# A change to a kernel

A Trainium2 kernel in raw Bass. Each change is traced through the code before it is run; then its result is given, and at the end why.

## The inputs

From the reference program:

~~~python
D_MODEL = 1024
BATCH = 1
SEQ = 256
DEPTH = 2
DEC_BATCH = 1
DEC_SEQ = 256
PAST_LEN = 128
HEAD_DIM = 64
N_Q_HEADS = 8
N_KV_HEADS = 2
Q_PER_KV = N_Q_HEADS // N_KV_HEADS
ATTN_WIDTH = N_Q_HEADS * HEAD_DIM
KV_WIDTH = N_KV_HEADS * HEAD_DIM
WINDOW = 128
ATTN_BLOCK = 128
KEY_SPAN = ATTN_BLOCK + 2 * WINDOW
ROPE_THETA = 10000.0
SSD_HEADS = 16
SSD_HEAD_DIM = 64
SSD_WIDTH = SSD_HEADS * SSD_HEAD_DIM
SSD_GROUPS = 2
SSD_HEADS_PER_GROUP = SSD_HEADS // SSD_GROUPS
SSD_STATE = 128
SSD_CONV = 5
SSD_CHUNK = 128
XBC_WIDTH = SSD_WIDTH + 2 * SSD_GROUPS * SSD_STATE
MIX_WIDTH = ATTN_WIDTH + SSD_WIDTH
IN_PROJ_WIDTH = ATTN_WIDTH + 2 * KV_WIDTH + SSD_WIDTH + XBC_WIDTH + 2 * SSD_HEADS
D_FF = 2816
FFN_CONV = 3
DEEPNORM_ALPHA = (2 * DEPTH) ** 0.25
DEEPNORM_BETA = (8 * DEPTH) ** -0.25
EPS = 1e-5
MASK_VALUE = -1e30
kernel_name = "hymba_style_bidir_ssd_swa_encoder"
_drawn_inputs = setup_inputs
def setup_inputs(seed: int = 0) -> dict:
    key = jax.random.key(seed)
    ks = jax.random.split(key, 24)
    f32 = jnp.float32
    nrm = lambda k, shape: jax.random.normal(k, shape, dtype=f32)
    dt0 = jnp.exp(jax.random.uniform(ks[9], (DEPTH, 2, SSD_HEADS), dtype=f32,
                                     minval=math.log(1e-3), maxval=math.log(1e-1)))
    return {
        "x_prompt": nrm(ks[0], (BATCH, SEQ, D_MODEL)),
        "x_sample": nrm(ks[1], (DEC_BATCH, DEC_SEQ, D_MODEL)),
        "ln_in_g": 1.0 + 0.02 * nrm(ks[2], (D_MODEL,)),
        "ln_in_b": 0.02 * nrm(ks[3], (D_MODEL,)),
        "w_in": nrm(ks[4], (DEPTH, D_MODEL, IN_PROJ_WIDTH)) * D_MODEL ** -0.5,
        "attn_sink": 0.5 * nrm(ks[5], (DEPTH, N_Q_HEADS)),
        "ssd_conv_w": nrm(ks[6], (DEPTH, SSD_CONV, XBC_WIDTH)) * SSD_CONV ** -0.5,
        "ssd_conv_b": 0.02 * nrm(ks[7], (DEPTH, XBC_WIDTH)),
        "ssd_a_log": jnp.log(jax.random.uniform(ks[8], (DEPTH, 2, SSD_HEADS), dtype=f32, minval=1.0, maxval=16.0)),
        "ssd_dt_bias": dt0 + jnp.log(-jnp.expm1(-dt0)),
        "ssd_d": 1.0 + 0.02 * nrm(ks[10], (DEPTH, SSD_HEADS)),
        "ssd_norm_g": 1.0 + 0.02 * nrm(ks[11], (DEPTH, SSD_WIDTH)),
        "w_out": nrm(ks[12], (DEPTH, MIX_WIDTH, D_MODEL)) * (MIX_WIDTH ** -0.5 * DEEPNORM_BETA),
        "ln1_g": 1.0 + 0.02 * nrm(ks[13], (DEPTH, D_MODEL)),
        "ln1_b": 0.02 * nrm(ks[14], (DEPTH, D_MODEL)),
        "w_up": nrm(ks[15], (DEPTH, D_MODEL, 2 * D_FF)) * D_MODEL ** -0.5,
        "ffn_conv_w": nrm(ks[16], (DEPTH, FFN_CONV, D_FF)) * FFN_CONV ** -0.5,
        "ffn_conv_b": 0.02 * nrm(ks[17], (DEPTH, D_FF)),
        "w_down": nrm(ks[18], (DEPTH, D_FF, D_MODEL)) * (D_FF ** -0.5 * DEEPNORM_BETA),
        "ln2_g": 1.0 + 0.02 * nrm(ks[19], (DEPTH, D_MODEL)),
        "ln2_b": 0.02 * nrm(ks[20], (DEPTH, D_MODEL)),
    }
def setup_inputs(seed=0):
    import zlib
    import numpy as np
    out = dict(_drawn_inputs(seed))
    spreads = {}
    factors = {'attn_sink': 8.0,
     'ssd_conv_b': 4.431,
     'ssd_d': 8.0,
     'ssd_norm_g': 6.741,
     'ffn_conv_b': 8.0}
    for name, (base, spread) in spreads.items():
        noise = np.random.default_rng([zlib.crc32(name.encode()), seed]).standard_normal(out[name].shape)
        drawn = base * np.exp(spread * noise) if base else spread * noise
        out[name] = __import__('jax').numpy.asarray(drawn.astype(out[name].dtype))
    for name, factor in factors.items():
        out[name] = (out[name] * factor).astype(out[name].dtype)
    return out
~~~

## The kernel

This version passes the check below. Parts that the changes do not touch are left out, as marked.

~~~python
from contextlib import ExitStack
import numpy as np
import concourse.bass as bass
from concourse import mybir
F32 = mybir.dt.float32
F32R = mybir.dt.float32r
ALU = mybir.AluOpType
ACT = mybir.ActivationFunctionType
AX_X = mybir.AxisListType.X
P = 128
DEPTH, D_MODEL, SEQ, NSEQ = 2, 1024, 256, 2
TOK = NSEQ * SEQ
BLK = 128
NBLK = TOK // BLK
HEAD = 64
QPK = 4
SSD_HEADS, SSD_WIDTH, STATE = 16, 1024, 128
HPG = 8
D_FF = 2816
CT = D_MODEL // P
FT = D_FF // P
ALPHA = (2 * DEPTH) ** 0.25
EPS = 1e-5
MASK = -1e30
SCALE = HEAD ** -0.5
U_DT = 0
U_K, U_V, U_Q = 1, 2, 3
U_CONV = 7
N_CONV = 12
U_Z = U_CONV + N_CONV
U_OUT = 27
N_OUT = 12
U_UP = U_OUT + N_OUT
U_DOWN = U_UP + 2 * FT
UNITS = U_DOWN + FT
RING = 3
assert UNITS % RING == 0 and U_UP % RING == 0
TURNS = UNITS // RING
PM = {}
PF = {}
def _columns(table, widths):
    at = 0
    for name, w in widths:
        table[name] = (at, at + w)
        at += w
    return at
PM_W = _columns(PM, [("conv_w", N_CONV * 5), ("conv_b", N_CONV), ("norm_g", CT), ("sink", 8),
                     ("a_log", 32), ("dt_bias", 32), ("d", SSD_HEADS)])
PF_W = _columns(PF, [("conv_w", FT * 3), ("conv_b", FT), ("ln1_g", CT), ("ln1_b", CT),
                     ("ln2_g", CT), ("ln2_b", CT)])
CN = {}
CN_W = _columns(CN, [("ident", P), ("avg", P), ("upper", P), ("lower", P), ("after", P),
                     ("before", P), ("rot", P), ("cos", SEQ), ("sin", SEQ), ("eps", 1),
                     ("ln_g", CT), ("ln_b", CT)])
SEGS = [(t, g, d) for g in range(2) for t in range(NBLK) for d in range(2)]
ATTN = [(t, g) for t in range(NBLK) for g in range(2)]
A0 = 8
SEG_SLOTS = {17: [0], 18: [1, 2], 19: [3], 20: [4, 5], 21: [6, 7], 22: [8, 9], 23: [10], 24: [11, 12],
             25: [13], 26: [14, 15]}
SEG_LAG = 2
def seg_steps(k, ahead=True):
# ... lines 62 to 66 left out
        out += [("SC", k)]
    n = k - SEG_LAG
    if n >= 0:
        m, d = divmod(n, 2)
        out += [("SD", n)]
        out += [("YO", m)] if d == 0 else [("YA", m)]
    return out
def mixer_schedule():
    steps = []
    for n in range(U_OUT):
        i = n - A0
        segs = SEG_SLOTS.get(n, [])
        steps += [("G", n), ("E", n)]
# ... lines 80 to 89 left out
        if n - 1 == U_V:
            steps += [("VT", 0)]
        if n - 1 == U_K:
            steps += [("ROT", 4)]
        if U_Q <= n - 1 < U_Q + 4:
            steps += [("ROT", n - 1 - U_Q)]
        j = n - 1 - U_CONV
        if j in (0, 1) or 4 <= j < N_CONV:
            steps += [("T", j)]
        if j == 4:
            steps += [("CB", 0)]
        if j == 5:
            steps += [("CB", 1)]
        steps += [("S", n + RING)]
        if 0 <= i < 8:
            steps += [("AX", i)]
        steps += [("F", n)]
        if 0 <= i < 8:
            steps += [("AD", i), ("AN", i)]
        if 0 <= i - 1 < 8:
            steps += [("AP", i - 1)]
        if n in (16, 21):
            m = 0 if n == 16 else 4
            steps += [("XD", m), ("XW", m), ("XW", m + 1), ("DS", m), ("XD", m + 1), ("DS", m + 1),
                      ("XW", m + 2), ("XW", m + 3)]
        if n in (19, 24):
            m = 2 if n == 19 else 6
            steps += [("XD", m), ("DS", m), ("XD", m + 1), ("DS", m + 1)]
        if n in (17, 22):
            m = 0 if n == 17 else 4
            steps += [("ST", m), ("ST", m + 1)]
        if n in (18, 23):
            m = 2 if n == 18 else 6
            steps += [("ST", m), ("ST", m + 1)]
# ... lines 124 to 146 left out
SCHED = mixer_schedule()
LINKS = 14 + 5 + 8 + 4 * 8 + 1
def trunk(nc, x_t, units, pm_d, pf_d, cn_d, y_t):
    ctx = ExitStack()
    with ctx:
        def sb(name, shape, dt=F32):
            return ctx.enter_context(nc.sbuf_tensor(name, shape, dt))
        def sem(name):
            return ctx.enter_context(nc.semaphore(name))
# ... lines 156 to 159 left out
        whi = sb("whi", [P, RING, 1024], F32R)
        wlo = sb("wlo", [P, RING, 1024], F32R)
        hhi = sb("hhi", [P, CT, TOK], F32R)
        hlo = sb("hlo", [P, CT, TOK], F32R)
        dt = sb("dt", [P, NBLK, 32])
        la = sb("la", [P, NBLK, 32])
        dec = sb("dec", [P, NBLK, 2, SSD_HEADS])
        dd = sb("dd", [P, NBLK, 2, SSD_HEADS])
        neg_a = sb("neg_a", [P, 32])
        ast = sb("ast", [P, 2, 6, QPK])
        big_i = sb("big_i", [P, P], F32R)
        cut = sb("cut", [P, 2, P], F32R)
        KB = 1024
        arena_h = sb("arena_h", [P, CT * TOK])
        arena = sb("arena", [P, 102 * KB // 4])
        base_h = nc.sbuf_base - 102 * KB - CT * TOK * 4
        base = nc.sbuf_base - 102 * KB
        def at(name, kb, shape, dtype=F32, start=None):
            return nc.alloc_sbuf_tensor_at(name, shape, dtype, offset=(base if start is None else start) + int(kb * KB))
        h = at("h", 0, [P, CT, TOK], start=base_h)
        zs = at("zs", 0, [P, CT, TOK], start=base_h)
        bc = at("bc", 0, [P, 4, TOK])
        ropet = at("ropet", 0, [P, TOK])
# ... lines 183 to 191 left out
        p_t = [at("p_t0", 38, [P, 2, 512]), at("p_t1", 4, [P, 2, 512], start=base_h)]
        cv = at("cv", 8, [P, 2, TOK], start=base_h)
        xsc = at("xsc", 12, [P, 2, TOK], start=base_h)
        ahi = at("ahi", 42, [P, N_OUT, TOK], F32R)
        alo = at("alo", 66, [P, N_OUT, TOK], F32R)
        xs_tm = at("xs_tm", 50, [P, NBLK, SSD_WIDTH])
        cb = at("cb", 74, [P, 2, 8, P])
        xd = at("xd", 82, [P, 2, 2, 512])
        seg_r = [at("seg_r0", 90, [P, HPG, P]), at("seg_r1", 38, [P, HPG, P])]
        sp = at("sp", 90, [P, 8, 128])
        seg_e = [at("seg_e0", 94, [P, HPG, P]), at("seg_e1", 98, [P, HPG, P]), at("seg_e2", 34, [P, HPG, P])]
        sq = at("sq", 0, [P, CT, TOK])
        pair = at("pair", 16, [P, 6, TOK])
        std = at("std", 98, [P, TOK])
        uhi = at("uhi", 0, [P, FT, TOK], F32R)
        ulo = at("ulo", 44, [P, FT, TOK], F32R)
        gcv = at("gcv", 88, [P, TOK])
        gsg = at("gsg", 90, [P, TOK])
        guf = at("guf", 92, [P, TOK])
        ps = ctx.enter_context(nc.psum_tensor("ps", [P, 8, 512], F32))
        def f(view):
            return view.bitcast(F32)
        def cst(name, lo=0, hi=None):
            a, b = CN[name]
            return cn[:, a + lo:(b if hi is None else a + hi)]
        def pmc(name, lo=0, hi=None):
            a, b = PM[name]
            return pm[:, a + lo:(b if hi is None else a + hi)]
# ... lines 220 to 223 left out
        raw_loaded = [sem(f"raw_loaded{k}") for k in range(RING)]
        unit_hi, unit_split, unit_used = sem("unit_hi"), sem("unit_split"), sem("unit_used")
        y_stored = sem("y_stored")
        link = sem("dve_link")
        dt_copied, dt_abs, dt_exp = sem("dt_copied"), sem("dt_abs"), sem("dt_exp")
        dtx_done, la_done, dec_done = sem("dtx_done"), sem("la_done"), sem("dec_done")
        dd_done = sem("dd_done")
        conv_center, conv_taps = sem("conv_center"), sem("conv_taps")
        conv_tanh, silu_done = sem("conv_tanh"), sem("silu_done")
        aux_full, t_evac, cb_done = sem("aux_full"), sem("t_evac"), sem("cb_done")
        proj_copied, rope_sin, rope_done = sem("proj_copied"), sem("rope_sin"), sem("rope_done")
        v_done, tanh_done, zs_done = sem("v_done"), sem("tanh_done"), sem("zs_done")
        xw_done, y_full, st_done, xd_done = sem("xw_done"), sem("y_full"), sem("st_done"), sem("xd_done")
        yd_done, r_done, seg_full = sem("yd_done"), sem("r_done"), sem("seg_full")
        exp_done, w_done, seg_used = sem("exp_done"), sem("w_done"), sem("seg_used")
        yo_done, ya_done, gated = sem("yo_done"), sem("ya_done"), sem("gated")
        as_const, as_full, as_max = sem("as_const"), sem("as_full"), sem("as_max")
        as_exp, as_den, as_norm = sem("as_exp"), sem("as_den"), sem("as_norm")
        pt0_done, pt1_done, ah_done, al_done = sem("pt0_done"), sem("pt1_done"), sem("ah_done"), sem("al_done")
        rms_sq, rms_mm, rms_std = sem("rms_sq"), sem("rms_mm"), sem("rms_std")
        ssd_normed, sh_done, sl_done = sem("ssd_normed"), sem("sh_done"), sem("sl_done")
        h_rebuilt, acc_done, res_done = sem("h_rebuilt"), sem("acc_done"), sem("res_done")
        ln_mean, ln_cent, ln_sq, ln_sqmm = sem("ln_mean"), sem("ln_cent"), sem("ln_sq"), sem("ln_sqmm")
        ln_rstd = sem("ln_rstd")
        pair_sum, pair_sq = sem("pair_sum"), sem("pair_sq")
# ... lines 249 to 254 left out
        aux_counted, y_counted = {}, {}
        def take(use, free, counted, key, releases, counts=True):
            use[key] = len(free)
            free.append(releases)
            if counts:
                counted[key] = len(counted) + 1
        n_t = 0
        for what, i in SCHED:
# ... lines 263 to 272 left out
                aux(("T", i), [(t_evac, 10, n_t)])
            elif what == "VT":
                aux(("VT", 0), [(v_done, 1, 1)])
            elif what == "ROT":
                aux(("ROT", i), [(rope_sin, 5, (i + 1) % 5 + 1)])
            elif what == "AP":
                yy(("AP", i, 0), [(pt0_done, 8, i + 1)])
                yy(("AP", i, 1), [(pt1_done, 8, i + 1)])
            elif what == "AV":
                aux(("AV", i), [(al_done, 8, i + 1)])
            elif what == "RS" and i == 0:
                aux(("RS", 0), [(rms_std, 1, 1)], False)
            elif what == "ST":
                aux(("ST", i), [(st_done, 8, i + 1)])
# ... lines 287 to 292 left out
        AUX_N, Y_N = len(aux_counted), len(y_counted)
        def aux_bank(key):
            return 6 + aux_use[key] % 2
        def y_bank(key):
            return 4 + y_use[key] % 2
        def wait_aux_free(eng, L, key):
            n = aux_use[key] - 2
            if n >= 0:
                for s, per, count in aux_free[n]:
                    eng.wait_ge(s, L * per + count)
        def wait_y_free(eng, L, key):
            n = y_use[key] - 2
            if n >= 0:
                for s, per, count in y_free[n]:
                    eng.wait_ge(s, L * per + count)
        def wait_aux_full(eng, L, key):
            eng.wait_ge(aux_full, L * AUX_N + aux_counted[key])
        def wait_y_full(eng, L, key):
            eng.wait_ge(y_full, L * Y_N + y_counted[key])
        ACC_ORDER = [4, 5, 6, 7, 0, 1, 2, 3]
        MEANS = [0, 1, 3, 2, 4]
        MEANS_AFTER = {4: 0, 6: 1}
        block = ctx.enter_context(nc.Block())
        @block.sync
        def _(sp_eng):
            for k in range(CT // 2):
                c = ACC_ORDER[2 * k]
                sp_eng.dma_start(h[:, c:c + 2, :], x_t[:, c:c + 2, :]).then_inc(x_loaded[c // 2], 16)
            sp_eng.wait_ge(x_loaded[ACC_ORDER[4] // 2], 16)
            for j in range(RING):
                sp_eng.dma_start(raw[:, j, :], units[j]).then_inc(raw_loaded[j], 16)
            with sp_eng.Fori(1, DEPTH * TURNS) as g:
                for j in range(RING):
                    sp_eng.wait_ge(unit_split, g * RING + (j - RING + 1))
                    sp_eng.dma_start(raw[:, j, :], units[g * RING + j]).then_inc(raw_loaded[j], 16)
            for j in range(RING):
                sp_eng.wait_ge(unit_split, (DEPTH * TURNS - 1) * RING + j + 1)
                sp_eng.dma_start(raw[:, j, :], units[j]).then_inc(raw_loaded[j], 16)
            for c in range(CT):
                sp_eng.wait_ge(y_ready, c + 1)
                sp_eng.dma_start(y_t[:, c, :], h[:, c, :]).then_inc(y_stored, 16)
            sp_eng.wait_ge(y_stored, CT * 16)
        @block.gpsimd
        def _(pool):
            def pair_sums(idx, res_count):
                for q in range(3):
                    if res_count is None:
                        pool.wait_ge(x_loaded[ACC_ORDER[2 * q] // 2], 16)
                    else:
                        pool.wait_ge(res_done, res_count + 2 * q + 2)
                    nc.gpsimd.tensor_tensor(pair[:, q, :], h[:, ACC_ORDER[2 * q], :], h[:, ACC_ORDER[2 * q + 1], :],
                                            ALU.add).then_inc(pair_sum, 1)
                for q in range(3):
                    pool.wait_ge(ln_sq, idx * CT + 2 * q + 2)
                    nc.gpsimd.tensor_tensor(pair[:, 3 + q, :], sq[:, 2 * q, :], sq[:, 2 * q + 1, :],
                                            ALU.add).then_inc(pair_sq, 1)
            pool.dma_start(cn[:], cn_d).then_inc(cn_loaded, 16)
            pair_sums(0, None)
            with pool.Fori(0, DEPTH) as L:
                pool.wait_ge(h_ready, (L * 2 + 1) * CT)
                pool.dma_start(pm[:], pm_d[L]).then_inc(pm_loaded, 16)
                pool.dma_start(pf[:], pf_d[L]).then_inc(pf_loaded, 16)
                pool.wait_ge(pm_loaded, L * 16 + 16)
                for what, i in SCHED:
                    if what == "AN":
                        pool.wait_ge(as_den, L * 8 + i + 1)
                        nc.gpsimd.tensor_tensor(sc[i % 2][:], sc[i % 2][:],
                                                ast[:, i % 2, 5, :].unsqueeze(2).broadcast_to((P, QPK, SEQ)),
                                                ALU.mult).then_inc(as_norm, 1)
                    elif what in ("XD", "XW", "DS"):
                        g, t = divmod(i, NBLK)
                        x = xs_tm[:, t, g * 512:(g + 1) * 512].rearrange("p (h c) -> p h c", c=HEAD)
                        scaled = (P, HPG, HEAD)
                        if i in (0, NBLK) and what == "XD":
                            pool.wait_ge(t_evac, L * 10 + 6 + 4 * g)
                            pool.wait_ge(dd_done, L + 1)
                        if what == "XD":
                            if i >= 2:
                                pool.wait_ge(seg_used, L * 16 + 2 * i - 2)
                            for d in range(2):
                                a0 = d * SSD_HEADS + g * HPG
# ... lines 374 to 376 left out
                        elif what == "XW":
                            if i == 0:
                                pool.wait_ge(as_full, L * 8 + 8)
                            if g == 1:
                                wait_aux_full(pool, L, ("ST", i - NBLK))
                            nc.gpsimd.tensor_tensor(xw[:, t, :].rearrange("p (h c) -> p h c", c=HEAD), x,
                                                    dd[:, t, t % 2, g * HPG:(g + 1) * HPG].unsqueeze(2).broadcast_to(scaled),
# ... lines 384 to 401 left out
        def _(act):
            A = nc.scalar.activation
            def split_hi(turn, slot, first=False):
                act.wait_ge(raw_loaded[slot], turn * 16 + 16)
                A(whi[:, slot, :], raw[:, slot, :], ACT.Copy).then_inc(unit_hi, 1)
            def split_next(L, n, more=0):
                act.wait_ge(unit_used, L * UNITS + n + 1 + more * RING)
                split_hi(L * TURNS + (n // RING + 1) + more, n % RING)
            def layer_norm(idx, bet, between=None):
                for c in range(CT):
                    act.wait_ge(ln_cent, idx * CT + c + 1)
                    A(sq[:, c, :], h[:, c, :], ACT.Square).then_inc(ln_sq, 1)
                if between:
                    between()
                act.wait_ge(ln_sqmm, idx + 1)
                A(std[:], ps[:, 5, :], ACT.Sqrt, bias=cst("eps")).then_inc(ln_std, 1)
                for c in range(CT):
                    act.wait_ge(ln_scaled, idx * CT + c + 1)
                    A(hhi[:, c, :], h[:, c, :], ACT.Identity, bias=bet[:, c:c + 1]).then_inc(ln_hi, 1)
# ... lines 421 to 424 left out
            def first_splits():
                for j in range(2):
                    split_hi(0, j)
            layer_norm(0, cst("ln_b"), first_splits)
            split_hi(0, 2)
            with act.Fori(0, DEPTH) as L:
                act.wait_ge(pm_loaded, L * 16 + 16)
                for what, i in SCHED:
# ... lines 433 to 455 left out
                    elif what == "SILU":
                        act.wait_ge(conv_taps, L * 4 * N_CONV + 4 * i + 4)
                        if i == 0:
                            act.wait_ge(rope_done, L * 5 + 5)
# ... lines 460 to 462 left out
                        A(dst, cv[:, i % 2, :], ACT.Tanh, scale=0.5).then_inc(conv_tanh, 1)
                    elif what == "SP":
                        act.wait_ge(dt_abs, L + 1)
                        A(sp[:, 2, :], sp[:, 1, :], ACT.Exp, scale=-1.0).then_inc(dt_exp, 1)
                        A(neg_a[:], pmc("a_log"), ACT.Exp).then_inc(dt_exp, 1)
                    elif what == "SM":
                        wait_aux_full(act, L, ("SM", 0))
                        A(dec[:].rearrange("p t d h -> p (t d h)"), ps[:, aux_bank(("SM", 0)), 0:128],
                          ACT.Exp).then_inc(dec_done, 1)
                    elif what == "T":
                        wait_aux_full(act, L, ("T", i))
                        dst = b_tm[:, :, i * P:(i + 1) * P] if i < 2 else xs_tm[:, :, (i - 4) * P:(i - 3) * P]
                        A(dst, ps[:, aux_bank(("T", i)), :].rearrange("p (t c) -> p t c", c=P),
                          ACT.Copy, scale=0.5).then_inc(t_evac, 1)
                    elif what == "VT":
                        wait_aux_full(act, L, ("VT", 0))
                        A(v_tm[:], ps[:, aux_bank(("VT", 0)), :].rearrange("p (t c) -> p t c", c=P),
                          ACT.Copy).then_inc(v_done, 1)
                    elif what == "ST":
                        t = i % NBLK
                        wait_aux_full(act, L, ("ST", i))
                        if i >= NBLK:
                            wait_y_full(act, L, ("YO", (i - NBLK) ^ 1))
                        A(st[:, t, :], ps[:, aux_bank(("ST", i)), :], ACT.Copy).then_inc(st_done, 1)
                    elif what == "SE":
                        act.wait_ge(seg_full, L * 16 + i + 1)
                        if i >= 3:
                            act.wait_ge(seg_used, L * 16 + i - 2)
                        A(seg_e[i % 3][:].rearrange("p h q -> p (h q)"),
                          ps[:, 2:4, :].rearrange("p b n -> p (b n)"), ACT.Exp).then_inc(exp_done, 1)
                    elif what == "AX":
                        act.wait_ge(as_max, L * 8 + i + 1)
                        if i >= 2:
                            wait_y_full(act, L, ("AP", i - 2, 1))
                        for j in range(QPK):
                            A(sc[i % 2][:, j, :], ps[:, 2 + j // 2, (j % 2) * SEQ:(j % 2 + 1) * SEQ], ACT.Exp, scale=SCALE,
                              bias=ast[:, i % 2, 1, j:j + 1], accum_out=ast[:, i % 2, 3, j:j + 1])
                        A(ast[:, i % 2, 4, :], ast[:, i % 2, 2, :], ACT.Exp).then_inc(as_exp, 1)
                    elif what == "AP":
                        wait_y_full(act, L, ("AP", i, 0))
                        if i >= 2:
                            wait_aux_full(act, L, ("AV", i - 2))
                        A(p_t[i % 2][:, 0, :], ps[:, y_bank(("AP", i, 0)), :], ACT.Copy).then_inc(pt0_done, 1)
                    elif what == "AV":
                        t, g = ATTN[i]
                        rows = slice(g * HEAD, (g + 1) * HEAD)
                        wait_aux_full(act, L, ("AV", i))
                        A(ahi[rows, 0:QPK, t * BLK:(t + 1) * BLK],
                          ps[rows, aux_bank(("AV", i)), :].rearrange("p (j q) -> p j q", q=BLK),
                          ACT.Copy).then_inc(ah_done, 1)
                    elif what == "RS":
                        act.wait_ge(gated, L * 8 + (4 if i < 4 else 8))
# ... lines 515 to 517 left out
                    elif what == "RMS":
                        act.wait_ge(rms_mm, L * CT + CT)
                        A(std[:], ps[:, aux_bank(("RS", 0)), :], ACT.Sqrt, bias=cst("eps")).then_inc(rms_std, 1)
                    elif what == "RN":
                        act.wait_ge(ssd_normed, L * CT + i + 1)
                        A(ahi[:, QPK + i, :], zs[:, i, :], ACT.Copy).then_inc(sh_done, 1)
                split_next(L, U_UP - 1)
                act.wait_ge(pf_loaded, L * 16 + 16)
# ... lines 526 to 554 left out
        def _(pe):
            mm = nc.tensor.matmul
            def three(out, slot, cols, xhi, xlo, start, stop):
                mm(out, whi[:, slot, cols], xhi, start=start, stop=False)
                mm(out, whi[:, slot, cols], xlo, start=False, stop=False)
                return mm(out, wlo[:, slot, cols], xhi, start=False, stop=stop)
            def by_columns(slot, bank):
                for c in range(CT):
                    last = three(ps[:, bank, :], slot, slice(c * P, (c + 1) * P), hhi[:, c, :], hlo[:, c, :],
                                 c == 0, c == CT - 1)
                last.then_inc(unit_used, 1)
            def first_units(norm):
                for c in range(CT):
                    pe.wait_ge(h_ready, norm * CT + c + 1)
                    for k in range(2):
                        last = three(ps[:, k, :], k, slice(c * P, (c + 1) * P), hhi[:, c, :], hlo[:, c, :],
                                     c == 0, c == CT - 1)
                        if c == CT - 1:
                            last.then_inc(unit_used, 1)
# ... lines 574 to 588 left out
            def mean(idx, q, res_count):
                if q < 3:
                    pe.wait_ge(pair_sum, idx * 3 + q + 1)
                    x = pair[:, q, :]
                else:
# ... lines 594 to 600 left out
                    if res_count is not None:
                        pe.wait_ge(res_done, res_count + 2)
                last = mm(ps[:, 4, :], cst("avg"), x, start=(q == MEANS[0]), stop=(q == MEANS[-1]))
                if q == MEANS[-1]:
                    last.then_inc(ln_mean, 1)
            def squares(idx):
                for q in range(5):
                    if q < 3:
                        pe.wait_ge(pair_sq, idx * 3 + q + 1)
                        x = pair[:, 3 + q, :]
                    else:
                        pe.wait_ge(ln_sq, idx * CT + CT - 4 + q)
                        x = sq[:, CT - 5 + q, :]
                    last = mm(ps[:, 5, :], cst("avg"), x, start=(q == 0), stop=(q == 4))
                last.then_inc(ln_sqmm, 1)
            pe.wait_ge(cn_loaded, 16)
            for q in MEANS:
                mean(0, q, None)
            squares(0)
            with pe.Fori(0, DEPTH) as L:
                for what, i in SCHED:
# ... lines 622 to 626 left out
                    elif what == "G" and i < U_OUT:
                        if i == 2:
                            pe.wait_ge(dt_copied, L + 1)
                        elif U_CONV <= i - 2 < U_Z:
                            pe.wait_ge(conv_taps, L * 4 * N_CONV + 4 * (i - 2 - U_CONV) + 4)
                        elif U_K <= i - 2 < U_CONV:
                            pe.wait_ge(proj_copied, L * 6 + i - 2 - U_K + 1)
# ... lines 634 to 693 left out
                    elif what == "ROT":
                        pe.wait_ge(proj_copied, L * 6 + (1 if i == 4 else 3 + i))
                        wait_aux_free(pe, L, (what, i))
                        mm(ps[:, aux_bank((what, i)), :], cst("rot"), qk[:, i, :], start=True,
                           stop=True).then_inc(aux_full, 1)
                    elif what == "ST":
                        g, t = divmod(i, NBLK)
                        pe.wait_ge(xw_done, L * 8 + i + 1)
                        wait_aux_free(pe, L, (what, i))
                        mm(ps[:, aux_bank((what, i)), :], b_tm[:, t, g * STATE:(g + 1) * STATE],
                           xw[:, t, :], start=True, stop=True).then_inc(aux_full, 1)
                    elif what == "YO":
                        g, t = divmod(i, NBLK)
                        pe.wait_ge(st_done, L * 8 + (i ^ 1) + 1)
                        wait_y_free(pe, L, (what, i))
                        mm(ps[:, y_bank((what, i)), :], bc[:, 2 + g, t * BLK:(t + 1) * BLK],
                           st[:, t ^ 1, :], start=True, stop=True).then_inc(y_full, 1)
                    elif what == "SB":
                        t, g, d = SEGS[i]
                        pe.wait_ge(r_done, L * 16 + i + 1)
                        if i >= 1:
                            pe.wait_ge(exp_done, L * 16 + i)
                        else:
                            pe.wait_ge(as_exp, L * 8 + 8)
                        for n in range(2):
                            last = mm(ps[:, 2 + n, :], cst("after" if d == 0 else "before"),
                                      seg_r[i % 2][:, 4 * n:4 * n + 4, :].rearrange("p h q -> p (h q)"), start=True, stop=True)
                        last.then_inc(seg_full, 1)
                    elif what == "SD":
                        t, g, d = SEGS[i]
                        m = i // 2
                        pe.wait_ge(xd_done, L * 16 + 2 * m + 2)
                        pe.wait_ge(w_done, L * 16 + i + 1)
# ... lines 727 to 771 left out
                                last = nc.tensor.transpose(ps[:, y_bank((what, i, kt)), j * BLK:(j + 1) * BLK],
                                                           sc[i % 2][:, j, kt * P:(kt + 1) * P], ident)
                            last.then_inc(y_full, 1)
                    elif what == "AV":
                        t, g = ATTN[i]
                        pe.wait_ge(v_done, L + 1)
                        pe.wait_ge(pt0_done, L * 8 + i + 1)
                        pe.wait_ge(pt1_done, L * 8 + i + 1)
                        wait_aux_free(pe, L, (what, i))
                        for kt in range(2):
                            last = mm(ps[g * HEAD:(g + 1) * HEAD, aux_bank((what, i)), :],
                                      v_tm[:, (t // 2) * 2 + kt, g * HEAD:(g + 1) * HEAD], p_t[i % 2][:, kt, :],
                                      start=(kt == 0), stop=(kt == 1))
                        last.then_inc(aux_full, 1)
# ... lines 786 to 794 left out
                def glu(I, p):
                    k = I * RING + p
                    pe.wait_ge(glu_done, L * FT + k + 1)
                    for half in range(2):
                        n = U_UP + 2 * p + half
                        pe.wait_ge(unit_split, L * UNITS + I * 2 * RING + (n + 1))
                        by_columns(n % RING, 2 * (p % RING) + half)
# ... lines 802 to 804 left out
                def down(k, n, start=False, residuals=None):
                    pe.wait_ge(unit_split, L * UNITS + k + (U_DOWN + 1))
                    pe.wait_ge(glu_ready, L * FT + k + 1)
                    if start:
                        pe.wait_ge(glu_done, L * FT + FT + RING)
                    if isinstance(k, int):
                        xhi, xlo = uhi[:, k, :], ulo[:, k, :]
                    else:
                        xhi = uhi[:, bass.ds(k, 1), :].rearrange("p a n -> p (a n)")
                        xlo = ulo[:, bass.ds(k, 1), :].rearrange("p a n -> p (a n)")
                    by_rows((U_DOWN + n) % RING, xhi, xlo, start, residuals, norm=L * 2 + 2)
# ... lines 816 to 823 left out
        def _(dve):
            V = nc.vector
            def split_lo(slot, count):
                dve.wait_ge(unit_hi, count)
                V.tensor_tensor(wlo[:, slot, :], raw[:, slot, :], f(whi[:, slot, :]), ALU.subtract).then_inc(unit_split, 1)
            def split_next(L, n, more=0):
                split_lo(n % RING, L * UNITS + (n + RING + 1) + more * RING)
            def residual(L, first, acc, rebuilt):
                for n, c in enumerate(ACC_ORDER):
                    if n < CT - 1:
                        dve.wait_ge(acc_done, acc + n + 1)
                    else:
                        dve.wait_ge(unit_used, first)
                    dve.wait_ge(rebuilt, L * CT + c + 1)
                    V.scalar_tensor_tensor(out=h[:, c, :], in0=h[:, c, :], scalar=ALPHA, in1=ps[:, c, :],
                                           op0=ALU.mult, op1=ALU.add).then_inc(res_done, 1)
            def low(idx, c, bet):
                dve.wait_ge(ln_hi, idx * CT + c + 1)
                V.scalar_tensor_tensor(out=hlo[:, c, :], in0=h[:, c, :], scalar=bet[:, c:c + 1],
                                       in1=f(hhi[:, c, :]), op0=ALU.add, op1=ALU.subtract).then_inc(h_ready, 1)
# ... lines 844 to 860 left out
            def first_splits():
                for j in range(2):
                    split_lo(j, j + 1)
# ... lines 864 to 867 left out
            with dve.Fori(0, DEPTH) as L:
                count = [0]
                def chain(ins):
                    count[0] += 1
                    ins.then_inc(link, 1)
                    dve.wait_ge(link, L * LINKS + count[0])
                dve.wait_ge(pm_loaded, L * 16 + 16)
                for what, i in SCHED:
# ... lines 876 to 904 left out
                    elif what == "SP":
# ... lines 906 to 924 left out
                        chain(V.scalar_tensor_tensor(out=dt[:].rearrange("p t c -> p (t c)"), in0=PL, scalar=2.0,
                                                     in1=MX, op0=ALU.mult, op1=ALU.add))
                        V.scalar_tensor_tensor(out=la[:], in0=dt[:], scalar=-1.0,
                                               in1=neg_a[:].unsqueeze(1).broadcast_to((P, NBLK, 32)),
                                               op0=ALU.mult, op1=ALU.mult).then_inc(la_done, 1)
                    elif what == "SM":
                        dve.wait_ge(dec_done, L + 1)
                        V.tensor_tensor(dd[:].rearrange("p t d h -> p (t d h)"), dt[:].rearrange("p t c -> p (t c)"),
                                        dec[:].rearrange("p t d h -> p (t d h)"), ALU.mult).then_inc(dd_done, 1)
                    elif what == "CB":
                        wait_aux_full(dve, L, (what, i))
                        src = ps[:, aux_bank((what, i)), :].rearrange("p (n q) -> p n q", q=P)
                        for d, m in enumerate(("upper", "lower")):
# ... lines 938 to 940 left out
                    elif what == "ROT":
# ... lines 942 to 946 left out
                        if n:
                            dve.wait_ge(rope_done, L * 5 + n)
                        V.tensor_tensor(tt, r, cst("sin").unsqueeze(1).broadcast_to((P, NSEQ, SEQ)), ALU.mult).then_inc(rope_sin, 1)
                        chain(V.tensor_tensor(x, x, cst("cos").unsqueeze(1).broadcast_to((P, NSEQ, SEQ)), ALU.mult))
                        dve.wait_ge(rope_sin, L * 5 + n + 1)
                        V.tensor_tensor(qk[:, i, :], qk[:, i, :], ropet[:], ALU.add).then_inc(rope_done, 1)
                    elif what == "SA":
                        t, g, d = SEGS[i]
                        if i == 1:
                            wait_aux_full(dve, L, ("AV", 7))
                        if i >= 2:
                            dve.wait_ge(seg_full, L * 16 + i - 1)
                        a0 = d * SSD_HEADS + g * HPG
                        V.tensor_tensor(seg_r[i % 2][:], cst("upper" if d == 0 else "lower").unsqueeze(1).broadcast_to((P, HPG, P)),
                                        la[:, t, a0:a0 + HPG].unsqueeze(2).broadcast_to((P, HPG, P)),
                                        ALU.mult).then_inc(r_done, 1)
                    elif what == "SC":
                        t, g, d = SEGS[i]
                        dve.wait_ge(exp_done, L * 16 + i + 1)
                        if i == 0:
                            dve.wait_ge(cb_done, L * 4 + 4)
# ... lines 968 to 994 left out
                    elif what == "AM":
# ... lines 996 to 1001 left out
                        chain(V.tensor_scalar(minus, top, -1.0, None, ALU.mult))
                        V.tensor_tensor(sink_in, sink, top, ALU.subtract).then_inc(as_max, 1)
                    elif what == "AD":
                        dve.wait_ge(as_exp, L * 8 + i + 1)
                        if i >= 2:
                            dve.wait_ge(as_norm, L * 8 + i - 1)
                        den = ast[:, i % 2, 5, :]
                        chain(V.tensor_tensor(den, ast[:, i % 2, 3, :], ast[:, i % 2, 4, :], ALU.add))
                        V.reciprocal(den, den).then_inc(as_den, 1)
                    elif what == "AP":
                        wait_y_full(dve, L, (what, i, 1))
                        if i >= 2:
                            wait_aux_full(dve, L, ("AV", i - 2))
                        V.tensor_copy(p_t[i % 2][:, 1, :], ps[:, y_bank((what, i, 1)), :]).then_inc(pt1_done, 1)
                    elif what == "AV":
                        t, g = ATTN[i]
                        rows = slice(g * HEAD, (g + 1) * HEAD)
                        dve.wait_ge(ah_done, L * 8 + i + 1)
                        V.tensor_tensor(alo[rows, 0:QPK, t * BLK:(t + 1) * BLK],
                                        ps[rows, aux_bank((what, i)), :].rearrange("p (j q) -> p j q", q=BLK),
                                        f(ahi[rows, 0:QPK, t * BLK:(t + 1) * BLK]), ALU.subtract).then_inc(al_done, 1)
                    elif what == "RMS":
                        dve.wait_ge(rms_std, L + 1)
# ... lines 1025 to 1091 left out
    def by_columns(w):
        n = w.shape[1] // P
        return w.reshape(CT, P, n, P).transpose(2, 1, 0, 3).reshape(n, P, D_MODEL)
    def channels(v):
        return v.reshape(-1, P).T
    def everywhere(v):
        return np.broadcast_to(v.reshape(1, -1), (P, v.size))
# ... lines 1099 to 1134 left out
def kernel(**inputs):
# ... lines 1136 to 1139 left out
    for name, a in lay_out(**{k: np.asarray(v) for k, v in inputs.items()}).items():
        a = np.ascontiguousarray(a)
        arrays[f"in_{name}"] = a
        args.append(nc.dram_tensor(f"in_{name}", a.shape, mybir.dt.from_np(a.dtype), kind="ExternalInput").ap())
    y_t = nc.dram_tensor("out_y", (P, CT, TOK), F32, kind="ExternalOutput").ap()
# ... lines 1145 to 1149 left out
~~~

## The check

Each version is built for the chip and then run in the instruction-level simulator with its race detector on. The run must end, and the outputs must be finite and agree with the reference within bounds. A version can fail by a data race, a semaphore race, a deadlock, NaN or inf, wrong values, a read of memory that it has not written, or a refusal by the build. The simulator fills memory that was never written with NaN and refuses most reads of bytes that still belong to an earlier tile.

## Change 1, to the kernel above

~~~diff
--- before.py
+++ after.py
@@ -70,6 +70,8 @@
         m, d = divmod(n, 2)
         out += [("SD", n)]
         out += [("YO", m)] if d == 0 else [("YA", m)]
+    if k % 2 and 2 <= (k + 1) // 2 < 8:
+        out += [("XD", (k + 1) // 2), ("DS", (k + 1) // 2)]
     return out
 def mixer_schedule():
     steps = []
@@ -93,13 +95,6 @@
             steps += [("ROT", 4)]
         if U_Q <= n - 1 < U_Q + 4:
             steps += [("ROT", n - 1 - U_Q)]
-        j = n - 1 - U_CONV
-        if j in (0, 1) or 4 <= j < N_CONV:
-            steps += [("T", j)]
-        if j == 4:
-            steps += [("CB", 0)]
-        if j == 5:
-            steps += [("CB", 1)]
         steps += [("S", n + RING)]
         if 0 <= i < 8:
             steps += [("AX", i)]
@@ -108,13 +103,18 @@
             steps += [("AD", i), ("AN", i)]
         if 0 <= i - 1 < 8:
             steps += [("AP", i - 1)]
-        if n in (16, 21):
-            m = 0 if n == 16 else 4
-            steps += [("XD", m), ("XW", m), ("XW", m + 1), ("DS", m), ("XD", m + 1), ("DS", m + 1),
-                      ("XW", m + 2), ("XW", m + 3)]
-        if n in (19, 24):
-            m = 2 if n == 19 else 6
-            steps += [("XD", m), ("DS", m), ("XD", m + 1), ("DS", m + 1)]
+        j = n - 1 - U_CONV
+        if j in (0, 1) or 4 <= j < N_CONV:
+            steps += [("T", j)]
+        if j == 4:
+            steps += [("CB", 0)]
+        if j == 5:
+            steps += [("CB", 1)]
+        if n == 16:
+            steps += [("XD", 0), ("XW", 0), ("XW", 1), ("XD", 1), ("DS", 0), ("DS", 1), ("XW", 2), ("XW", 3)]
+        if n in (20, 21):
+            m = 4 if n == 20 else 6
+            steps += [("XW", m), ("XW", m + 1)]
         if n in (17, 22):
             m = 0 if n == 17 else 4
             steps += [("ST", m), ("ST", m + 1)]
@@ -163,6 +163,8 @@
         hlo = sb("hlo", [P, CT, TOK], F32R)
         dt = sb("dt", [P, NBLK, 32])
         la = sb("la", [P, NBLK, 32])
+        la_hi = sb("la_hi", [P, NBLK, 32], F32R)
+        la_lo = sb("la_lo", [P, NBLK, 32], F32R)
         dec = sb("dec", [P, NBLK, 2, SSD_HEADS])
         dd = sb("dd", [P, NBLK, 2, SSD_HEADS])
         neg_a = sb("neg_a", [P, 32])
@@ -170,10 +172,11 @@
         big_i = sb("big_i", [P, P], F32R)
         cut = sb("cut", [P, 2, P], F32R)
         KB = 1024
+        ARENA_KB = 110
         arena_h = sb("arena_h", [P, CT * TOK])
-        arena = sb("arena", [P, 102 * KB // 4])
-        base_h = nc.sbuf_base - 102 * KB - CT * TOK * 4
-        base = nc.sbuf_base - 102 * KB
+        arena = sb("arena", [P, ARENA_KB * KB // 4])
+        base_h = nc.sbuf_base - ARENA_KB * KB - CT * TOK * 4
+        base = nc.sbuf_base - ARENA_KB * KB
         def at(name, kb, shape, dtype=F32, start=None):
             return nc.alloc_sbuf_tensor_at(name, shape, dtype, offset=(base if start is None else start) + int(kb * KB))
         h = at("h", 0, [P, CT, TOK], start=base_h)
@@ -197,11 +200,12 @@
         xs_tm = at("xs_tm", 50, [P, NBLK, SSD_WIDTH])
         cb = at("cb", 74, [P, 2, 8, P])
         xd = at("xd", 82, [P, 2, 2, 512])
-        seg_r = [at("seg_r0", 90, [P, HPG, P]), at("seg_r1", 38, [P, HPG, P])]
+        seg_hi = [at("seg_hi0", 90, [P, HPG, P], F32R), at("seg_hi1", 38, [P, HPG, P], F32R)]
+        seg_lo = [at("seg_lo0", 102, [P, HPG, P], F32R), at("seg_lo1", 106, [P, HPG, P], F32R)]
         sp = at("sp", 90, [P, 8, 128])
         seg_e = [at("seg_e0", 94, [P, HPG, P]), at("seg_e1", 98, [P, HPG, P]), at("seg_e2", 34, [P, HPG, P])]
         sq = at("sq", 0, [P, CT, TOK])
-        pair = at("pair", 16, [P, 6, TOK])
+        pair = at("pair", 16, [P, 5, TOK])
         std = at("std", 98, [P, TOK])
         uhi = at("uhi", 0, [P, FT, TOK], F32R)
         ulo = at("ulo", 44, [P, FT, TOK], F32R)
@@ -227,7 +231,7 @@
         link = sem("dve_link")
         dt_copied, dt_abs, dt_exp = sem("dt_copied"), sem("dt_abs"), sem("dt_exp")
         dtx_done, la_done, dec_done = sem("dtx_done"), sem("la_done"), sem("dec_done")
-        dd_done = sem("dd_done")
+        dd_done, la_high, la_split, r_low = sem("dd_done"), sem("la_high"), sem("la_split"), sem("r_low")
         conv_center, conv_taps = sem("conv_center"), sem("conv_taps")
         conv_tanh, silu_done = sem("conv_tanh"), sem("silu_done")
         aux_full, t_evac, cb_done = sem("aux_full"), sem("t_evac"), sem("cb_done")
@@ -239,7 +243,7 @@
         yo_done, ya_done, gated = sem("yo_done"), sem("ya_done"), sem("gated")
         as_const, as_full, as_max = sem("as_const"), sem("as_full"), sem("as_max")
         as_exp, as_den, as_norm = sem("as_exp"), sem("as_den"), sem("as_norm")
-        pt0_done, pt1_done, ah_done, al_done = sem("pt0_done"), sem("pt1_done"), sem("ah_done"), sem("al_done")
+        pt_done, ah_done, al_done = sem("pt_done"), sem("ah_done"), sem("al_done")
         rms_sq, rms_mm, rms_std = sem("rms_sq"), sem("rms_mm"), sem("rms_std")
         ssd_normed, sh_done, sl_done = sem("ssd_normed"), sem("sh_done"), sem("sl_done")
         h_rebuilt, acc_done, res_done = sem("h_rebuilt"), sem("acc_done"), sem("res_done")
@@ -276,8 +280,8 @@
             elif what == "ROT":
                 aux(("ROT", i), [(rope_sin, 5, (i + 1) % 5 + 1)])
             elif what == "AP":
-                yy(("AP", i, 0), [(pt0_done, 8, i + 1)])
-                yy(("AP", i, 1), [(pt1_done, 8, i + 1)])
+                yy(("AP", i, 0), [(pt_done, 8, i + 1)])
+                yy(("AP", i, 1), [(pt_done, 8, i + 1)])
             elif what == "AV":
                 aux(("AV", i), [(al_done, 8, i + 1)])
             elif what == "RS" and i == 0:
@@ -312,6 +316,7 @@
         ACC_ORDER = [4, 5, 6, 7, 0, 1, 2, 3]
         MEANS = [0, 1, 3, 2, 4]
         MEANS_AFTER = {4: 0, 6: 1}
+        SQUARES = [("tile", 0), ("tile", 1), ("pair", 0), ("pair", 1), ("tile", 6), ("tile", 7)]
         block = ctx.enter_context(nc.Block())
         @block.sync
         def _(sp_eng):
@@ -342,9 +347,9 @@
                         pool.wait_ge(res_done, res_count + 2 * q + 2)
                     nc.gpsimd.tensor_tensor(pair[:, q, :], h[:, ACC_ORDER[2 * q], :], h[:, ACC_ORDER[2 * q + 1], :],
                                             ALU.add).then_inc(pair_sum, 1)
-                for q in range(3):
-                    pool.wait_ge(ln_sq, idx * CT + 2 * q + 2)
-                    nc.gpsimd.tensor_tensor(pair[:, 3 + q, :], sq[:, 2 * q, :], sq[:, 2 * q + 1, :],
+                for q in range(2):
+                    pool.wait_ge(ln_sq, idx * CT + 2 * q + 4)
+                    nc.gpsimd.tensor_tensor(pair[:, 3 + q, :], sq[:, 2 * q + 2, :], sq[:, 2 * q + 3, :],
                                             ALU.add).then_inc(pair_sq, 1)
             pool.dma_start(cn[:], cn_d).then_inc(cn_loaded, 16)
             pair_sums(0, None)
@@ -359,11 +364,22 @@
                         nc.gpsimd.tensor_tensor(sc[i % 2][:], sc[i % 2][:],
                                                 ast[:, i % 2, 5, :].unsqueeze(2).broadcast_to((P, QPK, SEQ)),
                                                 ALU.mult).then_inc(as_norm, 1)
+                    elif what == "SA":
+                        t, g, d = SEGS[i]
+                        if i == 0:
+                            pool.wait_ge(la_split, L + 1)
+                        if i >= 2:
+                            pool.wait_ge(seg_full, L * 16 + i - 1)
+                        a0 = d * SSD_HEADS + g * HPG
+                        nc.gpsimd.tensor_tensor(seg_lo[i % 2][:],
+                                                cst("upper" if d == 0 else "lower").unsqueeze(1).broadcast_to((P, HPG, P)),
+                                                f(la_lo[:, t, a0:a0 + HPG]).unsqueeze(2).broadcast_to((P, HPG, P)),
+                                                ALU.mult).then_inc(r_low, 1)
                     elif what in ("XD", "XW", "DS"):
                         g, t = divmod(i, NBLK)
                         x = xs_tm[:, t, g * 512:(g + 1) * 512].rearrange("p (h c) -> p h c", c=HEAD)
                         scaled = (P, HPG, HEAD)
-                        if i in (0, NBLK) and what == "XD":
+                        if (what, i) in (("XD", 0), ("XW", NBLK)):
                             pool.wait_ge(t_evac, L * 10 + 6 + 4 * g)
                             pool.wait_ge(dd_done, L + 1)
                         if what == "XD":
@@ -466,6 +482,8 @@
                         A(sp[:, 2, :], sp[:, 1, :], ACT.Exp, scale=-1.0).then_inc(dt_exp, 1)
                         A(neg_a[:], pmc("a_log"), ACT.Exp).then_inc(dt_exp, 1)
                     elif what == "SM":
+                        act.wait_ge(la_done, L + 1)
+                        A(la_hi[:], la[:], ACT.Copy).then_inc(la_high, 1)
                         wait_aux_full(act, L, ("SM", 0))
                         A(dec[:].rearrange("p t d h -> p (t d h)"), ps[:, aux_bank(("SM", 0)), 0:128],
                           ACT.Exp).then_inc(dec_done, 1)
@@ -499,10 +517,11 @@
                               bias=ast[:, i % 2, 1, j:j + 1], accum_out=ast[:, i % 2, 3, j:j + 1])
                         A(ast[:, i % 2, 4, :], ast[:, i % 2, 2, :], ACT.Exp).then_inc(as_exp, 1)
                     elif what == "AP":
-                        wait_y_full(act, L, ("AP", i, 0))
+                        wait_y_full(act, L, ("AP", i, 1))
                         if i >= 2:
                             wait_aux_full(act, L, ("AV", i - 2))
-                        A(p_t[i % 2][:, 0, :], ps[:, y_bank(("AP", i, 0)), :], ACT.Copy).then_inc(pt0_done, 1)
+                        assert y_bank(("AP", i, 0)) == 4
+                        A(p_t[i % 2][:], ps[:, 4:6, :], ACT.Copy).then_inc(pt_done, 1)
                     elif what == "AV":
                         t, g = ATTN[i]
                         rows = slice(g * HEAD, (g + 1) * HEAD)
@@ -604,14 +623,14 @@
                 if q == MEANS[-1]:
                     last.then_inc(ln_mean, 1)
             def squares(idx):
-                for q in range(5):
-                    if q < 3:
-                        pe.wait_ge(pair_sq, idx * 3 + q + 1)
-                        x = pair[:, 3 + q, :]
+                for q, (what, n) in enumerate(SQUARES):
+                    if what == "pair":
+                        pe.wait_ge(pair_sq, idx * 2 + n + 1)
+                        x = pair[:, 3 + n, :]
                     else:
-                        pe.wait_ge(ln_sq, idx * CT + CT - 4 + q)
-                        x = sq[:, CT - 5 + q, :]
-                    last = mm(ps[:, 5, :], cst("avg"), x, start=(q == 0), stop=(q == 4))
+                        pe.wait_ge(ln_sq, idx * CT + n + 1)
+                        x = sq[:, n, :]
+                    last = mm(ps[:, 5, :], cst("avg"), x, start=(q == 0), stop=(q == len(SQUARES) - 1))
                 last.then_inc(ln_sqmm, 1)
             pe.wait_ge(cn_loaded, 16)
             for q in MEANS:
@@ -711,13 +730,16 @@
                     elif what == "SB":
                         t, g, d = SEGS[i]
                         pe.wait_ge(r_done, L * 16 + i + 1)
+                        pe.wait_ge(r_low, L * 16 + i + 1)
                         if i >= 1:
                             pe.wait_ge(exp_done, L * 16 + i)
                         else:
                             pe.wait_ge(as_exp, L * 8 + 8)
                         for n in range(2):
-                            last = mm(ps[:, 2 + n, :], cst("after" if d == 0 else "before"),
-                                      seg_r[i % 2][:, 4 * n:4 * n + 4, :].rearrange("p h q -> p (h q)"), start=True, stop=True)
+                            for part in (seg_hi, seg_lo):
+                                last = mm(ps[:, 2 + n, :], cut[:, 1 - d, :],
+                                          part[i % 2][:, 4 * n:4 * n + 4, :].rearrange("p h q -> p (h q)"),
+                                          start=(part is seg_hi), stop=(part is seg_lo))
                         last.then_inc(seg_full, 1)
                     elif what == "SD":
                         t, g, d = SEGS[i]
@@ -775,8 +797,7 @@
                     elif what == "AV":
                         t, g = ATTN[i]
                         pe.wait_ge(v_done, L + 1)
-                        pe.wait_ge(pt0_done, L * 8 + i + 1)
-                        pe.wait_ge(pt1_done, L * 8 + i + 1)
+                        pe.wait_ge(pt_done, L * 8 + i + 1)
                         wait_aux_free(pe, L, (what, i))
                         for kt in range(2):
                             last = mm(ps[g * HEAD:(g + 1) * HEAD, aux_bank((what, i)), :],
@@ -928,6 +949,8 @@
                                                in1=neg_a[:].unsqueeze(1).broadcast_to((P, NBLK, 32)),
                                                op0=ALU.mult, op1=ALU.mult).then_inc(la_done, 1)
                     elif what == "SM":
+                        dve.wait_ge(la_high, L + 1)
+                        V.tensor_tensor(la_lo[:], la[:], f(la_hi[:]), ALU.subtract).then_inc(la_split, 1)
                         dve.wait_ge(dec_done, L + 1)
                         V.tensor_tensor(dd[:].rearrange("p t d h -> p (t d h)"), dt[:].rearrange("p t c -> p (t c)"),
                                         dec[:].rearrange("p t d h -> p (t d h)"), ALU.mult).then_inc(dd_done, 1)
@@ -957,8 +980,8 @@
                         if i >= 2:
                             dve.wait_ge(seg_full, L * 16 + i - 1)
                         a0 = d * SSD_HEADS + g * HPG
-                        V.tensor_tensor(seg_r[i % 2][:], cst("upper" if d == 0 else "lower").unsqueeze(1).broadcast_to((P, HPG, P)),
-                                        la[:, t, a0:a0 + HPG].unsqueeze(2).broadcast_to((P, HPG, P)),
+                        V.tensor_tensor(seg_hi[i % 2][:], cst("upper" if d == 0 else "lower").unsqueeze(1).broadcast_to((P, HPG, P)),
+                                        f(la_hi[:, t, a0:a0 + HPG]).unsqueeze(2).broadcast_to((P, HPG, P)),
                                         ALU.mult).then_inc(r_done, 1)
                     elif what == "SC":
                         t, g, d = SEGS[i]
@@ -1008,11 +1031,6 @@
                         den = ast[:, i % 2, 5, :]
                         chain(V.tensor_tensor(den, ast[:, i % 2, 3, :], ast[:, i % 2, 4, :], ALU.add))
                         V.reciprocal(den, den).then_inc(as_den, 1)
-                    elif what == "AP":
-                        wait_y_full(dve, L, (what, i, 1))
-                        if i >= 2:
-                            wait_aux_full(dve, L, ("AV", i - 2))
-                        V.tensor_copy(p_t[i % 2][:, 1, :], ps[:, y_bank((what, i, 1)), :]).then_inc(pt1_done, 1)
                     elif what == "AV":
                         t, g = ATTN[i]
                         rows = slice(g * HEAD, (g + 1) * HEAD)
~~~

### Trace

1. Hunks in order.
- seg_steps appends `("XD", m), ("DS", m)` after odd k, with m=(k+1)//2 from 2 to 7.
- mixer_schedule moves T and CB behind S, AX, F, AD, AN and AP. XW(4..7) go to n=20 and 21, and the n=16 list is reordered.
- New la_hi and la_lo, 512 bytes each. The arena grows from 102 to 110 KiB.
- seg_r becomes seg_hi (90, 38) plus seg_lo (102, 106). pair has 5 tiles.
- Semaphores la_high, la_split and r_low appear; pt0_done and pt1_done become pt_done.
- Squares are summed in a new order: Pool makes two pairs, and PE reads six tiles.
- Pool gains SA; the t_evac/dd_done guard moves to XD(0) and XW(4).
- Act SM writes la_hi; Act AP copies both halves from banks 4 and 5.
- PE SB runs four F32R matmuls with `cut[:, 1 - d, :]`; AV waits pt_done.
- DVE SM writes la_lo, SA writes seg_hi, and its AP is gone.

2. Does it fit? The named tensors in bytes are: whi and wlo 24576; hhi and hlo 32768; dt, la, dec and dd 2048; la_hi and la_lo 1024; neg_a 128; ast 192; big_i 512; cut 1024; arena_h 16384; arena 112640. These make 191296. Lines 156 to 159 are left out; they have to hold cn, pm, pf and raw. From the tables cn is 1425*4=5700, pm 168*4=672 and pf 120*4=480. A raw shaped like whi is 12288. The total is 210436. The Trainium skill's SBUF page gives 224 KiB less 16 KiB, or 212992. About 2.5 KiB remains, more than small alignment padding takes. The four hidden lines match four tensors, so space closes on that reading.

3. Is every offset consistent? base and base_h both use ARENA_KB, and arena is still the last allocation. seg_lo0 covers 102-106 and seg_lo1 106-110. No printed tensor reaches past 102 (seg_e1 ends there), so no alias is visible. seg_hi takes exactly the old seg_r places.

4. la_hi and la_lo: who writes before whom? DVE SP ends with `.then_inc(la_done, 1)`. Act SM waits `la_done, L + 1`, writes la_hi and increments la_high. DVE SM waits `la_high, L + 1`, writes la_lo and increments la_split. Pool SA(0) waits `la_split, L + 1`. DVE SA reads la_hi after its own earlier la_high wait. The DVE-to-DVE read of la passes through Act's semaphore, so no pipeline hazard remains. Rewriting in the next layer: SB waits r_done and r_low, SE waits seg_full, and DVE SC waits exp_done, so all readers are covered. Closed.

5. seg_lo slots on Pool. i=0 and i=1 take slots 0 and 1. i=2 waits `seg_full, L*16 + 1`, so SB(0) is done. i=15 waits 14, so SB(13), the last reader of slot 1, is done. In the next layer SA(0) sits behind la_split, and SA(1) follows it on the same queue. By then DVE has passed exp_done for all 16 segments of the previous layer. Operands are SBUF only, as Pool requires.

6. Is SB correct? For each n, hi starts bank 2+n and lo stops it, adding on. The Trainium skill's PSUM page says the first matmul clears the bank's bits and later ones add; groups for n=0 and n=1 lie in different banks. The product is mask times la_hi plus mask times la_lo, and the mask is 0 or 1, so la is kept to split precision. Which mask is `cut[:, 1 - d, :]`? Its writes are in left-out lines, as are its uses beside big_i. If it is the attention window cut, plane 0 masks key > query (the "before" triangle) and plane 1 the other, so d=0 gives "after", which agrees with the old operand. SB(0) waits `as_exp, L * 8 + 8`, later than the attention that reads such constants. The printed lines do not settle the plane; nothing contradicts it.

7. AP merged. Act waits `("AP", i, 1)`, the later of two counts from PE, whose matmul-class instructions complete in program order. The assert fixes bank 4 for half 0, and the next take gives 5. Sixteen takes come before any YO (AP(7) is at n=16, segments begin at n=17), so parity holds. Bank reuse: AP(1,0) waits pt_done 1, AP(7,1) waits 7, and the first two takes after AP wait 8. The p_t slot: AP(2) waits AV(0) full. PE AV(i) waits pt_done i+1. A two-bank read matches SE's `ps[:, 2:4, :]`.

8. Which waits went with DVE's AP block? It held y_full and AV(i-2). DVE's write into p_t0's bytes, seg_hi1 at 38, still has `wait_aux_full(dve, L, ("AV", 7))`. The den slots keep as_norm, and alo keeps ah_done. Act now writes p_t1's second half, over h tile 3; PE had to pass h_ready before producing y_full, so the last DVE read of h is ordered. LINKS is unchanged, since neither removed nor added code uses chain.

9. XD and DS moves. XD(2) follows SD(1) at k=3 and waits `seg_used` 2. XD(7) at k=13 waits 12, and SD(11) is at that same k, earlier in the list. SD(4) at k=6 wants xd_done 6, given at k=3; SD(14) at k=16 wants 16, given at k=13. DS lines are left out; if DS scales xs_tm in place, XW must come first: XW0 and 1 precede DS0 and 1; XW2 and 3 at n=16 precede k=3; XW4 and 5 at n=20 precede k=7 at n=21; XW6 and 7 at n=21 precede k=11 at n=24. That holds.

10. The guard: XW(4) at n=20 waits t_evac L*10+10; T(11) is at n=19. XD(4) comes later on Pool, so it inherits the wait. XW(4) waits ST(0) at n=17, and XW(7) waits ST(3) at n=18. xw_done still rises in index order. No Pool wait points forward, so the new SA in Pool's queue makes no cycle with SB.

11. T and CB later in the slot. F(n) now precedes T(n-8). xsc has two planes; unit n uses the other plane than unit n-1, and T for unit n-2 lies in the previous slot. T could not have preceded its own SILU in the old order, as Act would then have blocked on itself. aux banks and counts are rebuilt from SCHED, and each release belongs to an earlier step. F's own lines are left out.

12. Squares. Pool q=0 waits 4 and adds tiles 2 and 3; q=1 waits 6 and adds 4 and 5. PE takes 0, 1, 2+3, 4+5, 6, 7: every tile once. pair_sq runs two per norm, matching `idx * 2 + n + 1`; indices 3 and 4 fit five tiles. Start is q=0 and stop q=5.

13. Weighing: no printed line gives a fault. The riskiest new access is Act's two-bank AP copy into p_t, closed by `wait_y_full(act, L, ("AP", i, 1))` with the bank assert; next is seg_lo, closed by r_low and seg_full. The residue is the plane of cut and the tight space. The forecast is a pass.

Verdict before the run: it passes the check (chance of passing: 82 in 100).

### Result

The version passed the check.

## Why change 1 passed

A near version failed with a data race:

~~~text
RaceCondition: Single-core race (core 0)
READ(xs_tm_69) without proper synchronization with prior op WRITE(xs_tm_69) which is Activation instruction #153, but this READ is only synchronized with Activation instructions through #150.
Prior Instruction I-1044 : ACT Activation wait:S[aux_full]>=R[Activation_tmp_1041] out=[dt.float32@xs_tm_69_set+896:[[4096, 128], [1024, 4], [1, 128]]] in=[dt.float32@ps_set+3584:[[4096, 128], [1, 512]], 0, 0.5, 0] func=ActivationFunctionType.Copy  update:S[t_evac]++1
[cut]
~~~

From that version to this one:

~~~diff
--- before.py
+++ after.py
@@ -380,5 +380,5 @@
                         x = xs_tm[:, t, g * 512:(g + 1) * 512].rearrange("p (h c) -> p h c", c=HEAD)
                         scaled = (P, HPG, HEAD)
-                        if i in (0, NBLK) and what == "XD":
+                        if (what, i) in (("XD", 0), ("XW", NBLK)):
                             pool.wait_ge(t_evac, L * 10 + 6 + 4 * g)
                             pool.wait_ge(dd_done, L + 1)
~~~

The place that broke in the near version was Pool's first read of the second half of `xs_tm`. Tile `i` reads columns `g * 512:(g + 1) * 512`, so tiles 4 to 7 need columns 512 to 1023, written by Act at T(8) to T(11). In the kernel before the change, `m = 4` at n=21 put XD(4) ahead of XW(4), so a guard on XD protected both. The change puts XW(4) and XW(5) at n=20, while XD(4) is appended at k=7, in slot 21. XW(4) is now the first reader.

The version that passed moves the guard with it: `if (what, i) in (("XD", 0), ("XW", NBLK)):` then waits `t_evac, L * 10 + 6 + 4 * g`, which is 10 in layer 0, all ten evacuations. XD(4) inherits it by Pool's queue.

The near version kept `if i in (0, NBLK) and what == "XD":`. Pool's last own `t_evac` wait before its XW(4) was for the earlier count of 6, and XW(4)'s own `aux_full` wait for ST(0) does not cover T(11). The message names the write: `xs_tm_69_set+896` with `t_evac`, and 896 = 7 * 128, which is T(11). The read was ordered only through Activation #150, not #153. The reading instruction is cut from the message, but the two versions differ only in this guard, and XW(4) is the first read in Pool's queue that goes without it. The rule, a read must be synchronized with the write's completion, comes from the message and the code.

The trace in hindsight. The forecast was right. Step 10 decided it: T(11) at n=19, XW(4) at n=20 with a wait of L*10+10, and XD(4) later on Pool. That is the line in which the near version differs, though step 13 ranked the AP copy and seg_lo as riskier. Recounted and agreeing: 210436 bytes, the offsets, the pt_done counts, xd_done 6 and 16, and the squares. 

Open doubts that the pass settles for the simulator: the plane of `cut[:, 1 - d, :]` in step 6, guessed from left-out lines; the fit in step 2, resting on an assumed raw; DS in step 9; and step 11, which rested on unprinted F and on an argument from the old order. A chip run is not run.

To carry over. When a schedule change makes a different step the first reader of a buffer on its queue, check that the wait guarding the buffer is attached to that new first reader, with the count of the last write it needs.
